# A change to a kernel

A Trainium2 kernel in raw Bass. Each change is traced through the code before it is run; then its result is given, and at the end why.

## The inputs

From the reference program:

~~~python
D_MODEL = 1024
BATCH = 1
SEQ = 512
DEPTH = 2
DEC_BATCH = 8
DEC_SEQ = 4
PAST_LEN = 2048
PAGE_SIZE = 128
N_EVEN = (DEPTH + 1) // 2
N_ODD = DEPTH // 2
WINDOW = 128
ATTN_HEADS = 8
KV_HEADS = 2
HEAD_DIM = 64
ATTN_WIDTH = ATTN_HEADS * HEAD_DIM
KV_WIDTH = KV_HEADS * HEAD_DIM
ROT_DIM = HEAD_DIM // 4
ROPE_THETA = 500000.0
S5_GROUP = 16
S5_WIDTH = D_MODEL // 2
S5_GROUPS = S5_WIDTH // S5_GROUP
S5_STATE = 64
EVEN_IN = ATTN_WIDTH + 2 * KV_WIDTH + S5_WIDTH
EVEN_MIX = ATTN_WIDTH + S5_WIDTH
ML_HEADS = 8
ML_DV = D_MODEL // ML_HEADS
ML_DK = ML_DV // 2
ML_CHUNK = 64
ML_QK = ML_HEADS * ML_DK
ML_WIDTH = ML_HEADS * ML_DV
ODD_IN = 2 * ML_QK + 2 * ML_WIDTH + 2 * ML_HEADS
D_FF = -(-8 * D_MODEL // (3 * 256)) * 256
EPS = 1e-6
kernel_name = 'hybrid_swa_s5_mlstm_step'
~~~

The reference program's inputs, by name, type and shape:

~~~text
x_prompt: float32 [1, 512, 1024]
x_sample: float32 [8, 4, 1024]
cache_k: float32 [1, 8, 128, 2, 64]
cache_v: float32 [1, 8, 128, 2, 64]
state_ssm_re: float32 [1, 8, 32, 64]
state_ssm_im: float32 [1, 8, 32, 64]
state_mlstm_c: float32 [1, 8, 8, 64, 128]
state_mlstm_n: float32 [1, 8, 8, 64]
state_mlstm_m: float32 [1, 8, 8]
norm_mix: float32 [2, 1024]
norm_ffn: float32 [2, 1024]
w_in_even: float32 [1, 1024, 1280]
q_norm: float32 [1, 64]
k_norm: float32 [1, 64]
attn_sinks: float32 [1, 8]
s5_a_re: float32 [1, 32, 64]
s5_a_im: float32 [1, 32, 64]
s5_log_dt: float32 [1, 32, 64]
s5_b_re: float32 [1, 32, 64, 16]
s5_b_im: float32 [1, 32, 64, 16]
s5_c_re: float32 [1, 32, 16, 64]
s5_c_im: float32 [1, 32, 16, 64]
s5_d: float32 [1, 32, 16]
s5_w_glu: float32 [1, 512, 512]
s5_b_glu: float32 [1, 512]
w_out_even: float32 [1, 1024, 1024]
w_in_odd: float32 [1, 1024, 3088]
ml_b_i: float32 [1, 8]
ml_b_f: float32 [1, 8]
ml_out_norm: float32 [1, 1024]
w_out_odd: float32 [1, 1024, 1024]
w_gate: float32 [2, 1024, 2816]
w_up: float32 [2, 1024, 2816]
w_down: float32 [2, 2816, 1024]
~~~

## The kernel

This version passes the check below. Parts that the changes do not touch are left out, as marked.

~~~python
import numpy as np
import concourse.bass as bass
from concourse import mybir
from concourse.alu_op_type import AluOpType as ALU
F32 = mybir.dt.float32
F32R = mybir.dt.float32r
ACT = mybir.ActivationFunctionType
AX = mybir.AxisListType
P = 128
D = 1024
DC = D // P
LP = 512
# ... lines 13 to 20 left out
QG = QH // KVH
# ... lines 22 to 33 left out
NEG = -1e30
# ... lines 35 to 37 left out
def constant_tables():
# ... lines 39 to 49 left out
    half = HD // 8
# ... lines 51 to 79 left out
    st = np.arange(LS)
    same = st[:, None] // NT == st[None, :] // NT
    cs = np.full((P, LS), NEG, f)
    cs[:LS] = np.where(same & (st[:, None] <= st[None, :]), 0, NEG)
    t["sample_causal"] = cs
# ... lines 85 to 113 left out
    def sync(self):
        for name, sem in self.open.items():
            self.eng.wait_ge(sem, self.count[name])
        self.open = {}
# ... lines 118 to 191 left out
def load_panels(K, sp, g, dmas, start=0, end=None):
# ... lines 193 to 207 left out
def split_lo(K, dve, g, s, i):
    dve.wait_ge(K.hi_ready[s], g.n[s] + i + 1)
    dve.tensor_tensor(K.wlo[s][:, 0:g.kc, :], K.wraw[s][:, 0:g.kc, :], K.whi[s][:, 0:g.kc, :].bitcast(F32),
                      ALU.subtract).then_inc(K.lo_ready[s], 1)
# ... lines 212 to 226 left out
        if after is not None and s in after.slots:
# ... lines 228 to 289 left out
def split_x_lo(K, dve, norm, chunks=range(DC)):
    for m in chunks:
        dve.wait_ge(K.sem("x_hi"), DC * norm + m + 1)
        dve.scalar_tensor_tensor(K.xl[:, m, :], K.resid[:, m, :], K.gains[:, norm, m:m + 1],
                                 K.xh[:, m, :].bitcast(F32), ALU.mult, ALU.subtract).then_inc(K.sem("x_lo"), 1)
def wait_x(K, pe, norm):
    return lambda k: pe.wait_ge(K.sem("x_lo"), DC * norm + k + 1)
def cmul(st, eng, s, out_r, out_i, ar, ai, br, bi, tmp):
    st(eng.tensor_tensor(out_r, ar, br, ALU.mult), s)
    st(eng.tensor_tensor(tmp, ai, bi, ALU.mult), s)
    st(eng.tensor_tensor(out_i, ar, bi, ALU.mult), s)
    st.sync()
    st(eng.tensor_tensor(out_r, out_r, tmp, ALU.subtract), s)
    st.sync()
    st(eng.tensor_tensor(tmp, ai, br, ALU.mult), s)
    st.sync()
    st(eng.tensor_tensor(out_i, out_i, tmp, ALU.add), s)
# ... lines 307 to 348 left out
def even_buffers(K):
    nc = K.nc
    B = K.ev = Product()
    r = Region(nc, K.scratch_at)
    area = r.at
    B.yh, B.yl = r("ev_yh", [P, DC, T], F32R), r("ev_yl", [P, DC, T], F32R)
    x = Region(nc, area)
    B.xs = Region(nc, area)("ev_xs", [P, 5, D])
    xi_at = x.at
    x_im = x("s5_x_i", [P, NPAIR, NSUB])
    B.X = [Region(nc, 24576 + 128 + T * 4)("s5_x_r", [P, NPAIR, NSUB]), x_im]
    e_at = x.at
    B.E = [x(f"s5_e_{c}", [P, NPAIR, P]) for c in "ri"]
    late = Region(nc, e_at)
    B.R = [late(f"s5_r_{c}", [P, NPAIR, NSUB]) for c in "ri"]
    B.decay = late("s5_decay", [P, NPAIR, NSUB])
    B.tp = late("s5_tp", [P, NPAIR, NSUB])
    B.rot = [x(f"s5_rot_{c}", [P, NPAIR, NSUB]) for c in "ri"]
    t_at = x.at
    B.f_tmp = x("s5_f_tmp", [P, NPAIR // 2, SUB + 1, S5H])
    B.XS = [x(f"s5_xs_{c}", [P, NPAIR, NB]) for c in "ri"]
# ... lines 370 to 372 left out
    B.kt, B.cos_q = late("s5_kt", [P, NPAIR // 4, P]), late("at_cos_q", [P, T])
    B.c_in = [early(f"s5_c_in_{c}", [P, 4, 2, S5P]) for c in "ri"]
    B.par_in = early("s5_par_in", [P, P])
    B.e_tmp = Region(nc, r.at)("s5_e_tmp", [P, NPAIR, SUB, S5H])
    B.proj = r("ev_proj", [P, NH // 2 + 1, T])
    f_at = r.at
    B.F = [r(f"s5_f_{c}", [P, NPAIR, SUB + 1, S5H]) for c in "ri"]
    g_at = r.at
    B.G = r("s5_g", [P, S5G, P])
    B.eb = [B.G[:, 0:NPAIR, :], B.G[:, NPAIR:2 * NPAIR, :]]
    u_at = r.at
    B.U = r("s5_u", [P, S5G, NB + NSUB + NB])
    early = Region(nc, u_at)
    B.b_in = [early(f"s5_b_in_{c}", [P, NPAIR, S5H]) for c in "ri"]
    B.gn = early("ev_gn", [4 * DC, P])
    h_at = r.at
    B.H = [r(f"s5_h_{c}", [P, NPAIR, NB + 1 + NSUB]) for c in "ri"]
    B.ub = Region(nc, h_at)("s5_ub", [P, 4, SUB * NS])
    early = Region(nc, h_at)
    B.junk, B.diag = early("ev_junk", [P, D]), early("ev_diag", [P, T])
    late = Region(nc, h_at)
    B.bbd = [late(f"s5_bbd_{c}", [P, NPAIR, 2 * S5H]) for c in "ri"]
    assert late.at <= r.at
    B.f_tmp2 = late("s5_f_tmp2", [P, NPAIR // 2, SUB + 1, S5H])
    assert late.at <= r.at
    B.pw = [r(f"s5_pw_{c}", [P, NPAIR, SUB + 1]) for c in "ri"]
    B.bb = [r(f"s5_bb_{c}", [P, NPAIR, S5H]) for c in "ri"]
    B.small, B.par = r("s5_small", [P, 18, NPAIR]), r("s5_par", [P, 3 * NPAIR])
    ct_at = r.at
    B.ct = [r(f"s5_ct_{c}", [P, NPAIR, S5H]) for c in "ri"]
    late = Region(nc, ct_at)
    B.h_nat = [late(f"s5_h_nat_{c}", [P, P]) for c in "ri"]
    B.fin_s = [late(f"s5_fin_s_{c}", [P, NB, NPAIR]) for c in "ri"]
    B.npw = r("s5_npw", [P, NPAIR, SUB + 1])
    B.fin_p, B.t8 = r("s5_fin_p", [P, 2, NPAIR]), r("s5_t8", [P, NPAIR, NB])
    B.d_in, B.b_glu = r("s5_d_in", [P, NPAIR // 4]), r("s5_b_glu_t", [P, 4])
    B.stat = r("ev_stat", [P, 5])
    B.g_qk, B.nsink, B.nsink_s = r("at_g_qk", [P, 2]), r("at_nsink", [P, QH]), r("at_nsink_s", [P, KVH])
    assert r.at <= 229368, r.at
    B.rot_tmp = K.ssum[:].rearrange("p t -> p t")[:, 0:LP].rearrange("p (j k) -> p j k", j=NPAIR)
    B.rot_w = K.sq[:, 0:5 * NPAIR].rearrange("p (x j a) -> p x j a", x=5, a=1)
    late = Region(nc, f_at)
    B.wg = late("s5_wg", [P, 4, 512])
    late = Region(nc, f_at + NPAIR * (SUB + 1) * S5H * 4)
    B.o_glu = [late(f"s5_o{x}", [P, T]) for x in range(2)]
    B.sg = [late(f"s5_sg{x}", [P, T]) for x in range(2)]
    assert late.at <= g_at
    B.up = [Region(nc, g_at + m * 4096)(f"s5_up{m}", [P, T]) for m in range(4)]
    y_at = [area + 4 * T * 4, area + 4 * T * 4 + 4096, area + 12 * T * 4, 24576 + 128 + T * 4]
    B.Y = [Region(nc, y_at[m])(f"s5_y{m}", [NS, SUB, P]) for m in range(4)]
    a = Region(nc, K.xh_at)
    B.kc, B.vc = a("at_kc", [P, NB, P]), a("at_vc", [P, NB, P])
    B.sband_in = Region(nc, a.at)("at_sband_in", [P, NB * WIN + LS])
    B.sband = a("at_sband", [P, NB * WIN + LS], F32R)
    B.qs, B.ptn = a("at_qs", [P, QG, LS]), [a(f"at_ptn{x}", [LS, P]) for x in range(2)]
    B.kc_in = Region(nc, a.at)("at_kc_in", [P, NB, P])
    B.pms = [a(f"at_ps{x}", [P, NB * WIN + LS]) for x in range(2)]
    B.pm = [Region(nc, a.at - 4224)("at_p0", [P, QG, 2 * P]), a("at_p1", [P, QG, 2 * P])]
    B.pts = [Region(nc, a.at + 4096 * x)(f"at_pts{x}", [P, NB, P]) for x in range(2)]
    B.pt = [a(f"at_pt{x}", [P, 2, 512]) for x in range(2)]
    assert a.at <= K.panels_at
    tails = [Region(nc, K.panels_at + n * FH * P * 4 + DC * P * 4) for n in range(6)]
    B.k_nat = [tails[0]("at_k_a", [P, 3, P]), tails[1]("at_k_b", [P, 2, P])]
    B.v_nat = [tails[2]("at_v_a", [P, 3, P]), tails[3]("at_v_b", [P, 2, P])]
    B.mx, B.nm = (tails[1]("at_" + n, [P, UN, QG]) for n in ("mx", "nm"))
    B.dk, B.es = (tails[3]("at_" + n, [P, UN, QG]) for n in ("dk", "es"))
    B.sw = [tails[4](f"at_swap_{n}", [P, P]) for n in "kq"]
    B.den, B.inv = tails[4]("at_den", [P, UN, QG]), tails[4]("at_inv", [P, 44])
    B.band_in = Region(nc, tails[5].at)("at_band_in", [P, 2 * P])
    B.band, B.identr = tails[5]("at_band", [P, 2 * P], F32R), tails[5]("at_identr", [P, P], F32R)
    tails = [Region(nc, K.panels_at + n * FH * P * 4 + DC * P * 4) for n in range(6)]
    B.c_sum, B.p_sum = tails[0]("s5_c_sum", [P, NPAIR, S5H]), tails[2]("s5_p_sum", [P, NPAIR, SUB + 1])
    B.b_dif, B.b_sum = (tails[n](f"s5_b_{m}", [P, NPAIR, S5H]) for n, m in ((1, "dif"), (3, "sum")))
    B.sq = Region(nc, 16512 + -(-K.places["head_back"][0] * 4 // 64) * 64)("at_sq", [P, T])
    B.u_d = nc.dram_tensor("u_scratch", [512, SUB * NS], F32, kind="Internal").ap()
    B.k_d = nc.dram_tensor("kernel_scratch", [S5H, S5G * P], F32, kind="Internal").ap()
def phase_even(K, block):
    nc, I, O, sem, ps, B = K.nc, K.I, K.O, K.sem, K.ps, K.ev
    proj, F, G, U, H, X, XS, E, R, rot, decay = B.proj, B.F, B.G, B.U, B.H, B.X, B.XS, B.E, B.R, B.rot, B.decay
    pw, npw, bb, ct, eb, sm = B.pw, B.npw, B.bb, B.ct, B.eb, small_rows(B.small)
# ... lines 453 to 455 left out
    S = {n: sem("e_" + n) for n in (
        "const", "par_in", "gn_in", "x_in0", "x_in1", "x_in2", "x_in3", "s5_in", "tab", "par_t", "gn_t", "gains", "small", "act", "x_t", "stat", "sln",
        "sinv", "diag", "bc", "rms", "c_t", "ct", "bb", "lam", "powers", "eb", "uz", "et", "e", "u_out", "u_in", "xpe", "xsb", "rot", "f", "f2", "ktp",
        "ktc", "ktd", "k_out", "idd", "zero", "g_in", "h_in", "h_t", "h0", "hz", "r", "scan", "h", "dec", "fin", "fin_t", "fin_sb", "hx",
        "bz", "ype", "ya", "yd", "yt", "up", "wg", "gelu", "glu", "sig", "o", "shi", "slo", "out", "misc",
        "cache", "band", "parts", "sq", "ssq", "ms", "rc", "inv", "swg", "vt", "v", "kct", "kc", "kt", "kn", "kb", "k", "swap", "qc", "cosg", "rs", "rope",
        "qs", "sc", "ns", "nm", "dk", "mx", "ex", "es", "den", "rd", "p", "t", "pa", "pd", "pv", "hi", "lo")}
# ... lines 463 to 482 left out
    def output_factors(half):
        js = slice(half * NPAIR // 2, (half + 1) * NPAIR // 2)
        sh = [P, NPAIR // 2, SUB + 1, S5H]
        return ([F[x][:, js] for x in range(2)],
                [ap[:, js].unsqueeze(2).broadcast_to(sh) for ap in (ct[0], ct[1], B.c_sum)],
                [ap[:, js].unsqueeze(3).broadcast_to(sh) for ap in (pw[0], npw, B.p_sum)])
# ... lines 489 to 494 left out
    def split_lo_of(dve, p):
        s, i = p % 2, p // 2
        dve.wait_ge(K.hi_ready[s], g.n[s] + i + 1)
        dve.tensor_tensor(K.wlo[s][:, 0:DC, :], K.wraw[s][:, 0:DC, :], K.whi[s][:, 0:DC, :].bitcast(F32),
                          ALU.subtract).then_inc(K.lo_ready[s], 1)
# ... lines 500 to 508 left out
        for n in tiles:
            eng.dma_start(B.k_d[:, n * 512:(n + 1) * 512], B.kt[n * S5H:(n + 1) * S5H].rearrange("p a x -> p (a x)"))                .then_inc(S["k_out"], 16)
    def kernel_to_g(eng, subs):
        kd_v = B.k_d.rearrange("h (g x) -> h g x", x=P)
        eng.wait_ge(S["k_out"], 128)
        eng.wait_ge(S["zero"], 2)
        for s in subs:
            row = SUB - 1 - s
            eng.dma_start(G[row * S5H:(row + 1) * S5H, :, s * S5H:P], kd_v[:, :, 0:P - s * S5H]).then_inc(S["g_in"], 16)
    @block.sync
    def _(sp):
        dmas = even_panel_dmas(K)
        def load(p):
            s, i = p % 2, p // 2
            if i:
                sp.wait_ge(K.lo_ready[s], g.n[s] + i)
            for dst, src in dmas(p):
                sp.dma_start(dst, src).then_inc(K.raw_ready[s], 16)
        x_v = I["x_prompt"][0].rearrange("(n p) d -> p n d", p=P)
        def quarter(n):
            sp.dma_start(B.xs[:, 0:4, n * 256:(n + 1) * 256], x_v[:, :, n * 256:(n + 1) * 256]).then_inc(S[f"x_in{n}"], 16)
        quarter(0)
        sp.dma_start(B.xs[0:LS, 4, :], I["x_sample"].rearrange("b t d -> (b t) d")).then_inc(S["x_in0"], 16)
        load(0)
        quarter(1)
        quarter(2)
        load(1)
        quarter(3)
        for x, nm_ in enumerate(("re", "im")):
            sp.dma_start(B.b_in[x][:], I["s5_b_" + nm_][0].rearrange("(j two) p h -> (two p) j h", two=2)).then_inc(S["s5_in"], 16)
            cv = I["s5_c_" + nm_][0].rearrange("g h p -> (g h) p").rearrange("(m q) p -> q m p", q=P)
            for two in range(2):
                sp.dma_start(B.c_in[x][:, :, two, :], cv).then_inc(S["s5_in"], 16)
        skip, last = K.places["head_back"], K.places["band"][0]
        sp.dma_start(K.cst[:, P:skip[0]], I["tables"][:, P:skip[0]]).then_inc(S["tab"], 16)
        sp.dma_start(K.cst[:, skip[1]:last], I["tables"][:, skip[1]:last]).then_inc(S["tab"], 16)
        sp.dma_start(B.band_in[:], K.table_dram("band")).then_inc(S["band"], 16)
        load(2)
        dv = I["s5_d"][0].rearrange("(m a two) h -> m two h a", m=4, two=2)
        for n in range(8):
            sp.dma_start(B.d_in[n * S5H:(n + 1) * S5H, :], dv[n // 2, n % 2], allow_slow_non_contiguous=True).then_inc(S["misc"], 16)
        sp.dma_start(B.b_glu[:], I["s5_b_glu"][0].rearrange("(m p) -> p m", p=P), allow_slow_non_contiguous=True)\
            .then_inc(S["misc"], 16)
        for x, n in enumerate(("q_norm", "k_norm")):
            for two in range(2):
                sp.dma_start(B.g_qk[rows(two), x:x + 1], I[n].rearrange("a d -> d a")).then_inc(S["misc"], 16)
        sp.dma_start(B.nsink[:], I["attn_sinks"][0].partition_broadcast(P)).then_inc(S["misc"], 16)
        sv = I["attn_sinks"].rearrange("a (kv c) -> a c kv", c=QG)
        for c in range(QG):
            sp.dma_start(B.nsink_s[c * LS:(c + 1) * LS, :], sv[0, c].partition_broadcast(LS),
                         allow_slow_non_contiguous=True).then_inc(S["misc"], 16)
        load(3)
        load(4)
        for m in range(4):
            taken(sp, m)
            sp.dma_start(B.u_d[m * P:(m + 1) * P, :], B.ub[:, m, :]).then_inc(S["u_out"], 16)
            if m < 3:
                load(5 + m)
# ... lines 567 to 574 stand in the diff
        load(10)
        load(11)
        kernel_out(sp, range(0, 8))
        kernel_to_g(sp, range(0, SUB))
        panel_ended(sp, 8)
        panel_ended(sp, 9)
        sp.dma_start(B.kc_in[:], I["cache_k"][0].rearrange("b w h d -> w b (h d)")).then_inc(S["cache"], 16)
        sp.dma_start(B.sband_in[:], K.table_dram("sample_band")).then_inc(S["cache"], 16)
        sp.dma_start(B.vc[:], I["cache_v"][0].rearrange("b w h d -> w b (h d)")).then_inc(S["cache"], 16)
        for o, x in ((9, "cache_k"), (10, "cache_v")):
            sp.dma_start(O[o][0, :, 0:WIN - NT], I[x][0, :, NT:WIN]).then_inc(S["out"], 16)
        sp.wait_ge(S["kn"], 3)
        sp.wait_ge(S["v"], 3)
        sp.dma_start(O[2][0, 0].rearrange("w h d -> w (h d)"), B.k_nat[1][:, 0, :]).then_inc(S["out"], 16)
        sp.dma_start(O[3][0, 0].rearrange("w h d -> w (h d)"), B.v_nat[1][:, 0, :]).then_inc(S["out"], 16)
        sp.wait_ge(S["ype"], 4)
        sp.dma_start(B.wg[:], I["s5_w_glu"][0].rearrange("(k p) n -> p k n", p=P)).then_inc(S["wg"], 16)
        def sample_out(b):
            for o, t in ((9, B.k_nat[1][b * NT:(b + 1) * NT, 1, :]), (10, B.v_nat[1][b * NT:(b + 1) * NT, 1, :])):
                sp.dma_start(O[o][0, b, WIN - NT:WIN].rearrange("w h d -> w (h d)"), t).then_inc(S["out"], 16)
        sp.wait_ge(S["fin_sb"], 3)
        fin_pt = B.t8[0:32].rearrange("p j b -> p (j b)")
        for x in range(2):
            sp.dma_start(O[4 + x][0, 0].rearrange("(j two) p -> j (two p)", two=2), fin_pt[16 * x:16 * x + 16, :]).then_inc(S["out"], 16)
            sp.dma_start(O[11 + x][0].rearrange("b (j two) p -> (b j) (two p)", two=2), B.h_nat[x][:]).then_inc(S["out"], 16)
        for p in range(12, EVEN_PANELS + 2):
            load(p)
            if p < 16:
                sample_out(2 * (p - 12))
                sample_out(2 * (p - 12) + 1)
        sp.wait_ge(S["out"], 16 * 24)
        sp.wait_ge(S["slo"], 4)
        odd_loads(K, sp)
    @block.tensor
    def _(pe):
        def panel(p, k0=0, k1=DC, a=(K.xh, K.xl), before=None, order=range(DC)):
            s, i = p % 2, p // 2
            if k0 == 0:
                pe.wait_ge(K.lo_ready[s], g.n[s] + i + 1)
                if p in (1, 2):
                    pe.wait_ge(sem("resid_prompt"), DC)
                    pe.wait_ge(sem("resid_sample"), DC)
                elif p:
                    taken(pe, {3: 0, 4: 1, EVEN_OUT: EVEN_OUT - 1, EVEN_OUT + 1: EVEN_OUT - 2}.get(p, p - 2))
            b = acc_bank(p)
            for n in range(k0, k1):
                k = order[n]
                if before is not None:
                    before(k)
                for w, x, start, stop in ((K.whi, a[0], n == 0, False), (K.whi, a[1], False, False),
                                          (K.wlo, a[0], False, n == DC - 1)):
                    for h in range(2):
                        ins = pe.matmul(ps[:, b + h, 0:HT], w[s][:, k, :], x[:, k, h * HT:(h + 1) * HT],
                                        start=start, stop=stop)
            if k1 == DC:
                ins.then_inc(K.panel_done[s], 1)
        pe.wait_ge(S["const"], 16)
        pe.wait_ge(S["gn_in"], 64)
# ... lines 633 to 643 left out
        x_chunk(0)
        pe.wait_ge(S["par_in"], 48)
        pe.transpose(ps[:, 0, 0:48], B.par_in[0:48, :], K.cst[0:48, 0:48]).then_inc(S["par_t"], 1)
        x_chunk(1)
        x_chunk(2)
        pe.wait_ge(S["small"], 1)
        pe.wait_ge(S["gains"], 1)
        def then_chunk(k):
            pe.wait_ge(sem("x_lo"), k + 1)
        for k in range(DC):
            panel(0, k, k + 1, before=then_chunk)
            if k + 3 < DC:
                x_chunk(k + 3)
        panel(1, 0, 4)
        pe.wait_ge(S["s5_in"], 96)
        for x in range(2):
            for m in range(4):
                ins = pe.transpose(ps[:, 6 + x, m * P:(m + 1) * P], B.c_in[x][:, m, :, :].rearrange("p a b -> p (a b)"), K.ident)
        ins.then_inc(S["c_t"], 1)
        panel(1, 4)
        panel(2, 0, 6)
        pe.wait_ge(S["diag"], 2)
        pe.wait_ge(S["ct"], 4)
        for n in range(4):
            pe.matmul(ps[:, 6, n * P:(n + 1) * P], K.ones[:], B.diag[:, n * P:(n + 1) * P], start=True, stop=True)
        pe.matmul(ps[:, 7, 0:LS], K.ones[0:LS, :], B.diag[0:LS, LP:T], start=True, stop=True).then_inc(S["bc"], 1)
        panel(2, 6)
        panel(3)
        panel(4, 0, 4)
        def inputs_by_row(k):
            x, b = k // 4, k % 4
            if k == 0:
                pe.wait_ge(S["eb"], 5)
                pe.wait_ge(S["rms"], 2)
                taken(pe, 2)
            if k >= 4:
                pe.wait_ge(S["e"], k - 3)
            for m in range(4):
                ins = pe.transpose(ps[:, 4 + b, m * P:(m + 1) * P], eb[x][:, 4 * b + m, :], K.ident)
            ins.then_inc(S["et"], 1)
        for k in range(4):
            inputs_by_row(k)
        panel(4, 4)
        panel(5, 0, 4)
        for k in range(4, 8):
            inputs_by_row(k)
        panel(5, 4)
        def increments(n):
            x, (j0, j1) = n // 3, PORTIONS[n % 3]
            if n == 0:
                pe.wait_ge(S["u_in"], 16 * SUB)
                pe.wait_ge(S["e"], 8)
            if n >= 2:
                pe.wait_ge(S["xsb"], 2 * (n - 1))
            for j in range(j0, j1):
                for two in range(2):
                    hp = slice(two * S5P, (two + 1) * S5P)
                    ins = pe.matmul(ps[hp, 5 + n % 2, (j - j0) * NS:(j - j0 + 1) * NS], E[x][:, j, hp], U[:, 2 * j + two, NB:NB + NS],
# ... lines 702 to 709 stand in the diff
                for x in range(2):
                    for m in range(4):
                        j = 4 * m + a
                        ins = pe.matmul(ps[m * LS:(m + 1) * LS, 5, a * P:(a + 1) * P], B.bbd[x][:, j, :],
                                        F[x][:, j, 0:SUB, :].rearrange("p a b -> p (a b)"), start=x == 0, stop=x == 1)
            ins.then_inc(S["ktp"], 1)
        def head_sums(n):
            c = NORMED[n]
            pe.wait_ge(S["sq"], n + 1)
            squares = cos if n else B.sq[:]
            for i in range(4):
                pe.matmul(ps[:, 4, 8 * n + 2 * i:8 * n + 2 * i + 2], squares[:, i * P:(i + 1) * P], cols[:, NH - 2:NH], start=True, stop=True)
            at, col = (0, 42) if n == 0 else (c * LS, 40)
            pe.matmul(ps[at:at + LS, 4, col:col + 2], squares[:, LP:T], cols[:, NH - 2:NH], start=True, stop=True).then_inc(S["ssq"], 1)
        def swapped(n):
            c, w = NORMED[n], B.sw[min(n, 1)]
            taken(pe, EVEN_ORDER.index(c))
            pe.matmul(ps[:, 7, :], w[:], proj[:, c, 0:LP], start=True, stop=True)
            pe.matmul(ps[:, 4, swapped_sample(n)], w[:], proj[:, c, LP:T], start=True, stop=True).then_inc(S["swap"], 1)
        def key_rows():
            pe.wait_ge(S["rope"], 1)
            pe.wait_ge(S["ms"], 2)
            for i in range(4):
                pe.transpose(ps[:, 7, i * P:(i + 1) * P], proj[:, 4, i * P:(i + 1) * P], K.ident)
            pe.transpose(ps[0:LS, 4, K_T], proj[:, 4, LP:T], K.ident).then_inc(S["kt"], 1)
        def key_columns():
            pe.wait_ge(S["kn"], 3)
            for i in range(4):
                pe.transpose(ps[:, 7, i * P:(i + 1) * P], nat(B.k_nat, i), K.ident)
            pe.transpose(ps[:, 4, K_B], B.k_nat[1][0:LS, 1, :], K.cst[0:LS, 0:LS]).then_inc(S["kb"], 1)
        def value_rows():
            for i in range(4):
                pe.transpose(ps[:, 7, i * P:(i + 1) * P], proj[:, 5, i * P:(i + 1) * P], K.ident)
            pe.transpose(ps[0:LS, 4, V_T], proj[:, 5, LP:T], K.ident).then_inc(S["vt"], 1)
        panel(6, 0, 2)
        pe.wait_ge(S["e"], 8)
        head_sums(0)
        pe.wait_ge(S["swg"], 2)
        swapped(0)
        panel(6, 2, 4)
        increments(0)
        panel(6, 4, 6)
        increments(1)
        panel(6, 6)
        increments(2)
        panel(7, 0, 2)
        increments(3)
        panel(7, 2, 4)
        increments(4)
        panel(7, 4, 6)
        increments(5)
        panel(7, 6)
        key_rows()
        panel(8, 0, 1)
        kernel_rows()
        panel(8, 1, 2)
        pe.wait_ge(S["kn"], 3)
        head_sums(1)
# ... lines 768 to 812 left out
        def values(u):
            i, hh = units[u]
            pe.wait_ge(S["pa"], u + 1)
            pe.wait_ge(S["pd"], u + 1)
# ... lines 817 to 889 left out
        def sample_transposes(kv):
            u = 8 + kv
            pe.wait_ge(S["p"], u + 1)
            if kv:
                pe.wait_ge(S["pa"], u)
                pe.wait_ge(S["pd"], u)
# ... lines 896 to 901 left out
        def sample_values(kv):
            u = 8 + kv
            pe.wait_ge(S["pa"], u + 1)
            pe.wait_ge(S["pd"], u + 1)
# ... lines 906 to 964 left out
    def _(act):
# ... lines 966 to 1011 left out
            act.activation(v, v, ACT.Exp, scale=-0.5).then_inc(S["sinv"], 1)
        act.wait_ge(S["c_t"], 1)
        for x in range(2):
            cp = ps[:, 6 + x, :].rearrange("p (j two h) -> p j two h", two=2, h=S5H)
            for two in range(2):
                hp = slice(two * S5P, (two + 1) * S5P)
                act.copy(ct[x][hp, :, :], cp[hp, :, two, :]).then_inc(S["ct"], 1)
        split_hi_of(act, 3)
        act.wait_ge(S["bc"], 1)
        act.copy(K.rstd[:, 0:LP], ps[:, 6, :]).then_inc(S["rms"], 1)
        act.copy(K.rstd[:, LP:T], ps[:, 7, 0:LS]).then_inc(S["rms"], 1)
        split_hi_of(act, 4)
        split_hi_of(act, 5)
        def take_inputs(k):
            act.wait_ge(S["et"], k + 1)
            act.copy(E[k // 4][:, 4 * (k % 4):4 * (k % 4) + 4, :].rearrange("p a b -> p (a b)"), ps[:, 4 + k % 4, :])\
                .then_inc(S["e"], 1)
        act.wait_ge(S["diag"], 2)
        for k in range(4):
            take_inputs(k)
        split_hi_of(act, 6)
        for k in range(4, 8):
            take_inputs(k)
        u_rows(act, range(SUB // 2, SUB))
        split_hi_of(act, 7)
        def squared(n):
            c = NORMED[n]
            taken(act, EVEN_ORDER.index(c))
            if n == 1:
                act.wait_ge(S["rope"], 1)
                act.wait_ge(S["cosg"], 2)
            elif n:
                act.wait_ge(S["ssq"], n)
            act.activation(cos if n else B.sq[:], proj[:, c, :], ACT.Square).then_inc(S["sq"], 1)
        def take_increments(n):
            x, (j0, j1) = n // 3, PORTIONS[n % 3]
            act.wait_ge(S["xpe"], n + 1)
            if n == 0:
                act.wait_ge(S["rot"], 1)
            v = ps[:, 5 + n % 2, 0:(j1 - j0) * NS].rearrange("p (j c) -> p j c", c=NS)
            act.copy(X[x][:, j0:j1, :], v[:, :, 0:NSUB]).then_inc(S["xsb"], 1)
            act.copy(XS[x][:, j0:j1, :], v[:, :, NSUB:NS]).then_inc(S["xsb"], 1)
        squared(0)
        take_increments(0)
        act.wait_ge(S["ms"], 2)
        act.wait_ge(S["rc"], 2)
        act.activation(B.inv[:, 0:8], B.inv[:, 0:8], ACT.Sqrt).then_inc(S["inv"], 1)
        act.activation(B.inv[0:LS, 42:44], B.inv[0:LS, 42:44], ACT.Sqrt).then_inc(S["inv"], 1)
        take_increments(1)
        take_increments(2)
        split_hi_of(act, 8)
        act.wait_ge(S["band"], 16)
        act.copy(B.band[:], B.band_in[:]).then_inc(S["parts"], 1)
        act.copy(B.identr[:], K.ident).then_inc(S["parts"], 1)
        for n in range(3, 6):
            take_increments(n)
        act.wait_ge(S["bz"], 2)
        act.wait_ge(S["eb"], 1)
        for x in range(2):
# ... lines 1071 to 1077 stand in the diff
        split_hi_of(act, 9)
        act.wait_ge(S["ktp"], 1)
        act.copy(B.kt[:].rearrange("p a x -> p (a x)"), ps[:, 5, :]).then_inc(S["ktc"], 1)
        squared(2)
        act.wait_ge(S["kb"], 1)
        act.copy(proj[:, 4, 0:LP], ps[:, 7, :]).then_inc(S["k"], 1)
        act.copy(proj[:, 4, LP:T], ps[:, 4, K_B]).then_inc(S["k"], 1)
        act.wait_ge(S["vt"], 1)
        act.copy(B.v_nat[0][:].rearrange("p n x -> p (n x)"), ps[:, 7, 0:3 * P]).then_inc(S["v"], 1)
        act.copy(B.v_nat[1][:, 0, :], ps[:, 7, 3 * P:4 * P]).then_inc(S["v"], 1)
        act.copy(B.v_nat[1][0:LS, 1, :], ps[0:LS, 4, V_T]).then_inc(S["v"], 1)
        act.wait_ge(S["h_t"], 1)
        act.wait_ge(S["ktp"], 1)
        for x in range(2):
            act.copy(H[x][:, :, 0:NB].rearrange("p j b -> p b j"), ps[:, 6, x * P:(x + 1) * P].rearrange("p (b j) -> p b j", b=NB))\
                .then_inc(S["h0"], 1)
        split_hi_of(act, 10)
        squared(3)
        split_hi_of(act, 11)
        squared(4)
        act.wait_ge(S["rc"], 3)
        act.activation(B.inv[:, 8:42], B.inv[:, 8:42], ACT.Sqrt, scale=1.0 / HD).then_inc(S["inv"], 1)
        def exps(u):
            act.wait_ge(S["nm"], u + 1)
            if u < 8:
                i, hh = units[u]
                ks = keys(u)
                if u >= 2:
                    act.wait_ge(S["t"], u - 1)
                for cc in range(2):
                    for kv in range(2):
                        src = ps[:, 2 * ((u + 1) % 2) + kv, :].rearrange("p (c k) -> p c k", c=2)[:, cc, ks]
                        at = 8 + 8 * (2 * hh + cc) + 2 * i + kv
                        ins = act.activation(pm[u % 2][:, 2 * cc + kv, ks], src, ACT.Exp, scale=B.inv[:, at:at + 1],
                                             bias=nm[:, u, 2 * cc + kv:2 * cc + kv + 1], accum_out=den[:, u, 2 * cc + kv:2 * cc + kv + 1])
                ins.then_inc(S["ex"], 1)
                n = QG
            else:
                kv = u - 8
                act.wait_ge(S["t"], 7 + kv)
                for x, (lo, hi) in enumerate(((0, 512), (512, 1024), (1024, 1056))):
                    ins = act.activation(B.pms[kv][:, lo:hi], ps[:, ((0, 1, 2), (3, 5, 6))[kv][x], 0:hi - lo], ACT.Exp,
                                         scale=B.inv[:, 40 + kv:41 + kv], bias=nm[:, u, 0:1], accum_out=den[:, u, x:x + 1])
                ins.then_inc(S["ex"], 1)
                n = 1
            act.wait_ge(S["dk"], u + 1)
            act.activation(es[:, u, 0:n], dk[:, u, 0:n], ACT.Exp).then_inc(S["es"], 1)
        def take_probs(u):
            if u < 8:
                act.wait_ge(S["t"], u + 1)
                ks = slice(0, 512) if units[u][0] else slice(256, 512)
                act.copy(pt[u % 2][:, 0, ks], ps[:, 4, ks]).then_inc(S["pa"], 1)
                return
            kv = u - 8
            act.wait_ge(S["t"], u + 1)
            act.copy(B.ptn[kv][:], ps[0:LS, 2, P:2 * P])
            act.copy(B.pts[kv][:, 0:4, :].rearrange("p b w -> p (b w)"), ps[:, 4, :]).then_inc(S["pa"], 1)
        def high_out(u):
# ... lines 1136 to 1193 left out
    def _(dve):
        st = Steps(dve)
# ... lines 1196 to 1200 left out
        def angles():
# ... lines 1202 to 1207 left out
            st(dve.tensor_scalar(sm("k"), sm("k"), ROUND, None, ALU.subtract), s)
# ... lines 1209 to 1228 left out
        def scales():
# ... lines 1230 to 1246 left out
            st(dve.tensor_tensor(sm("ci"), sm("ci"), sm("t2"), ALU.subtract), s)
# ... lines 1248 to 1302 left out
        st(dve.tensor_tensor(B.b_dif[:], bb[1][:], bb[0][:], ALU.subtract), sb)
# ... lines 1304 to 1308 left out
        se = S["eb"]
        sh = [P, NPAIR, SUB, S5H]
        ev = [eb[x].rearrange("p j (s h) -> p j s h", h=S5H) for x in range(2)]
        pb = [ap[:, :, 0:SUB].unsqueeze(3).broadcast_to(sh) for ap in (pw[0], pw[1], B.p_sum)]
        bv = [ap[:].unsqueeze(2).broadcast_to(sh) for ap in (bb[0], B.b_dif, B.b_sum)]
        dve.wait_ge(S["sinv"], 2)
        dve.wait_ge(S["const"], 16)
        dve.tensor_tensor(B.diag[:, 0:LP].rearrange("p (n c) -> p n c", n=4), K.ident.unsqueeze(1).broadcast_to([P, 4, P]),
                          B.stat[:, 0:4].unsqueeze(2).broadcast_to([P, 4, P]), ALU.mult).then_inc(S["diag"], 1)
        dve.tensor_scalar(B.diag[0:LS, LP:T], K.ident[0:LS, 0:LS], B.stat[0:LS, 4:5], None, ALU.mult).then_inc(S["diag"], 1)
        dve.wait_ge(S["powers"], 1)
        dve.tensor_tensor(ev[0], pb[2], bv[0], ALU.mult).then_inc(se, 1)
        split_lo_of(dve, 3)
        dve.tensor_tensor(ev[1], pb[0], bv[1], ALU.mult).then_inc(se, 1)
        evac(0)
        evac(1)
        dve.wait_ge(se, 2)
        dve.tensor_tensor(ev[1], ev[1], ev[0], ALU.add).then_inc(se, 1)
        split_lo_of(dve, 4)
        dve.tensor_tensor(B.e_tmp[:], pb[1], bv[2], ALU.mult).then_inc(se, 1)
        evac(2)
        dve.wait_ge(se, 4)
        dve.tensor_tensor(ev[0], ev[0], B.e_tmp[:], ALU.subtract).then_inc(se, 1)
        panel_end(3)
        dve.wait_ge(S["tab"], 32)
        dve.wait_ge(S["misc"], 16 * 18)
        for x in range(2):
            dve.tensor_scalar(B.sw[x][:], swap, B.g_qk[:, 1 - x:2 - x], None, ALU.mult).then_inc(S["swg"], 1)
        dve.tensor_scalar(B.nsink[:], B.nsink[:], -1.0, None, ALU.mult).then_inc(S["ns"], 1)
        dve.tensor_scalar(B.nsink_s[:], B.nsink_s[:], -1.0, None, ALU.mult).then_inc(S["ns"], 1)
        dve.tensor_scalar(B.b_glu[:], B.b_glu[:], 0.5, None, ALU.mult).then_inc(S["ns"], 1)
        dve.wait_ge(S["et"], 4)
        dve.memset(G[:, 0:NPAIR, :], 0.0).then_inc(S["zero"], 1)
        panel_end(4)
        dve.wait_ge(S["et"], 8)
        dve.memset(G[:, NPAIR:2 * NPAIR, :], 0.0).then_inc(S["zero"], 1)
        panel_end(5)
        def norm(src, rws, cs, k):
            dve.tensor_scalar(B.inv[rws, cs], src, 1.0 / HD, EPS, ALU.mult, ALU.add).then_inc(S["ms"], 1)
            dve.wait_ge(S["ms"], k)
            dve.reciprocal(B.inv[rws, cs], B.inv[rws, cs]).then_inc(S["rc"], 1)
        def rotated(n):
            dve.wait_ge(S["swap"], n + 1)
            dve.tensor_tensor(B.sq[:, 0:LP], ps[:, 7, :], sin[:, 0:LP], ALU.mult)
            dve.tensor_tensor(B.sq[:, LP:T], ps[:, 4, swapped_sample(n)], sin[:, LP:T], ALU.mult).then_inc(S["rs"], 1)
        def rope(n):
            c = NORMED[n]
            dve.wait_ge(S["sq"], n + 1)
            if n:
                dve.wait_ge(S["cosg"], 2)
                dve.tensor_tensor(proj[:, c, :], proj[:, c, :], B.cos_q[:], ALU.mult).then_inc(S["qc"], 1)
            else:
                dve.scalar_tensor_tensor(proj[:, c, :], proj[:, c, :], B.g_qk[:, 1:2], cos, ALU.mult, ALU.mult).then_inc(S["qc"], 1)
            dve.wait_ge(S["qc"], n + 1)
            dve.wait_ge(S["rs"], n + 1)
            dve.tensor_tensor(proj[:, c, :], proj[:, c, :], B.sq[:], ALU.add).then_inc(S["rope"], 1)
        rotated(0)
        rope(0)
        norm(ps[:, 4, 0:8], slice(0, P), slice(0, 8), 1)
        norm(ps[0:LS, 4, 42:44], slice(0, LS), slice(42, 44), 2)
# ... lines 1369 to 1387 stand in the diff
        dve.tensor_tensor(heads(B.k_nat[0][:].rearrange("p n x -> p (n x)"), 6), heads(ps[:, 7, 0:3 * P], 6),
                          iv[:, 0:6].unsqueeze(2).broadcast_to([P, 6, HD]), ALU.mult).then_inc(S["kn"], 1)
        dve.tensor_tensor(heads(B.k_nat[1][:, 0, :], 2), heads(ps[:, 7, 3 * P:4 * P], 2), iv[:, 6:8].unsqueeze(2).broadcast_to([P, 2, HD]),
                          ALU.mult).then_inc(S["kn"], 1)
        dve.tensor_tensor(heads(B.k_nat[1][0:LS, 1, :], 2), heads(ps[0:LS, 4, K_T], 2),
                          B.inv[0:LS, 42:44].unsqueeze(2).broadcast_to([LS, 2, HD]), ALU.mult).then_inc(S["kn"], 1)
        sr, t = S["r"], B.tp[:]
        dve.wait_ge(S["xsb"], 12)
        dve.wait_ge(S["rot"], 1)
        st(dve.tensor_tensor(R[0][:], X[0][:], rot[0][:], ALU.mult), sr)
        st(dve.tensor_tensor(t, X[1][:], rot[1][:], ALU.mult), sr)
        st(dve.tensor_tensor(R[1][:], X[1][:], rot[0][:], ALU.mult), sr)
        split_lo_of(dve, 9)
        rotated(1)
        rope(1)
        st.sync()
        st(dve.tensor_tensor(R[0][:], R[0][:], t, ALU.add), sr)
        st.sync()
        st(dve.tensor_tensor(t, X[0][:], rot[1][:], ALU.mult), sr)
        id4, idd = B.t8[:, 0:2, :].rearrange("p a b -> p (a b)"), B.t8[:, 2:10, :].rearrange("p (a x) b -> p a (x b)", a=4)
        dve.tensor_reduce(id4, K.ident.rearrange("p (x h) -> p h x", h=S5H), AX.X, ALU.add).then_inc(S["idd"], 1)
        dve.wait_ge(S["idd"], 1)
        dve.tensor_tensor(idd, id4.unsqueeze(1).broadcast_to([P, 4, S5H]), B.d_in[:].unsqueeze(2).broadcast_to([P, 4, S5H]), ALU.mult)\
            .then_inc(S["idd"], 1)
        dve.wait_ge(S["idd"], 2)
        dve.wait_ge(S["ktc"], 1)
        dve.tensor_tensor(B.kt[:, :, 0:S5H], B.kt[:, :, 0:S5H], idd, ALU.add).then_inc(S["ktd"], 1)
        st.sync()
        st(dve.tensor_tensor(R[1][:], R[1][:], t, ALU.subtract), sr)
        st.sync()
        fl = lambda ap: ap.rearrange("p j c -> p (j c)")
        dve.wait_ge(S["dec"], 2)
        rotated(2)
        rope(2)
        evac(8)
        for x in range(2):
            st(dve.tensor_tensor_scan(fl(X[x][:]), fl(decay[:]), fl(R[x][:]), 0.0, ALU.mult, ALU.add), sr)
        st.sync()
        evac(9)
        h = [H[x][:, :, NB + 1:NB + 1 + NSUB] for x in range(2)]
        st(dve.tensor_tensor(R[0][:], X[0][:], rot[0][:], ALU.mult), sr)
        rotated(3)
        rope(3)
        st(dve.tensor_tensor(t, X[1][:], rot[1][:], ALU.mult), sr)
        st(dve.tensor_tensor(R[1][:], X[1][:], rot[0][:], ALU.mult), sr)
        st.sync()
        dve.wait_ge(S["ktp"], 1)
        dve.tensor_tensor(h[0], R[0][:], t, ALU.subtract).then_inc(S["h"], 1)
        rotated(4)
        rope(4)
        dve.wait_ge(S["h"], 1)
        st(dve.tensor_tensor(t, X[0][:], rot[1][:], ALU.mult), sr)
        st(dve.memset(H[0][:, :, NB:NB + 1], 0.0), S["hz"])
        st(dve.memset(H[1][:, :, NB:NB + 1], 0.0), S["hz"])
        dve.wait_ge(S["ssq"], 5)
        norm(ps[:, 4, 8:42], slice(0, P), slice(8, 42), 3)
        st.sync()
        dve.tensor_tensor(h[1], R[1][:], t, ALU.add).then_inc(S["h"], 1)
        def maxima(u):
# ... lines 1447 to 1476 left out
            dve.tensor_tensor(du, nu, ns, ALU.subtract).then_inc(S["dk"], 1)
# ... lines 1478 to 1496 left out
        def take_probs(u):
            dve.wait_ge(S["t"], u + 1)
            if u < 8:
# ... lines 1500 to 1502 left out
                dve.tensor_copy(pt[u % 2][:, 1, ks], ps[:, 7, ks]).then_inc(S["pd"], 1)
            else:
                dve.tensor_copy(B.pts[u - 8][:, 4:8, :].rearrange("p b w -> p (b w)"), ps[:, 7, :]).then_inc(S["pd"], 1)
        def low_out(u):
            dve.wait_ge(S["hi"], u + 1)
            if u < 8:
                i, hh = units[u]
                cs, ts, src = slice(2 * hh, 2 * hh + 2), slice(i * P, (i + 1) * P), ps[:, 4, 0:2 * P].rearrange("p (c t) -> p c t", c=2)
            else:
                cs, ts, src = slice(0, QG), slice(LP, T), ps[:, 2, 0:P].rearrange("p (c t) -> p c t", c=QG)
            dve.tensor_tensor(B.yl[:, cs, ts], src, B.yh[:, cs, ts].bitcast(F32), ALU.subtract).then_inc(S["lo"], 1)
# ... lines 1514 to 1538 left out
        def low_s5(m):
            dve.wait_ge(S["shi"], m + 1)
            dve.scalar_tensor_tensor(perm(B.yl[:, 4 + m, 0:LP], SUB, NSUB), natural(B.o_glu[m % 2], 0, LP, SUB, NSUB), 0.5,
                                     perm(B.yh[:, 4 + m, 0:LP].bitcast(F32), SUB, NSUB), ALU.mult, ALU.subtract)
            dve.scalar_tensor_tensor(perm(B.yl[:, 4 + m, LP:T], NT, NB), natural(B.o_glu[m % 2], LP, T, NT, NB), 0.5,
                                     perm(B.yh[:, 4 + m, LP:T].bitcast(F32), NT, NB), ALU.mult, ALU.subtract).then_inc(S["slo"], 1)
# ... lines 1545 to 1576 left out
                split_lo_of(dve, 6 + u)
        normed(8)
        glu_out(3)
        low_s5(3)
        take_probs(8)
        maxima(9)
        normed(9)
        take_probs(9)
        low_out(8)
        for c in range(DC):
            evac(EVEN_OUT + c)
            if c < DC - 1:
                split_lo_of(dve, EVEN_OUT + c + 2)
            split_wide_lo(K, dve, 1, c)
        split_lo_of(dve, EVEN_PANELS + 1)
    @block.gpsimd
    def _(pool):
        st = Steps(pool)
        s = S["scan"]
        sr = sem("e_pool")
        w = [B.rot_w[:, x] for x in range(2)]
        v = [B.rot_w[:, 2 + x] for x in range(2)]
        tq = B.rot_w[:, 4]
        pool.wait_ge(S["act"], 4)
        st(pool.tensor_copy(w[0], sm("wr").unsqueeze(2)), sr)
        st(pool.tensor_copy(w[1], sm("wi").unsqueeze(2)), sr)
        st.sync()
        for k in range(3):
            cmul(st, pool, sr, *v, *w, *w, tq)
            w, v = v, w
        pool.wait_ge(S["lam"], 2)
        st(pool.memset(pw[0][:, :, 0:1], 1.0), sr)
        st(pool.memset(pw[1][:, :, 0:1], 0.0), sr)
        st(pool.tensor_copy(pw[0][:, :, 1:2], sm("lr").unsqueeze(2)), sr)
        st(pool.tensor_copy(pw[1][:, :, 1:2], sm("li").unsqueeze(2)), sr)
        st.sync()
        for n in (1, 2, 4):
            a = [pw[x][:, :, 1:n + 1] for x in range(2)]
            wb = [pw[x][:, :, n:n + 1].broadcast_to([P, NPAIR, n]) for x in range(2)]
            cmul(st, pool, sr, pw[0][:, :, n + 1:2 * n + 1], pw[1][:, :, n + 1:2 * n + 1], *a, *wb, B.rot_tmp[:, :, 0:n])
        pool.tensor_tensor(B.p_sum[:], pw[0][:], pw[1][:], ALU.add).then_inc(S["powers"], 1)
        st(pool.tensor_tensor(npw[:], pw[0][:], pw[1][:], ALU.subtract), sr)
        st.sync()
        st(pool.memset(rot[0][:, :, 0:1], 1.0), sr)
        st(pool.memset(rot[1][:, :, 0:1], 0.0), sr)
        st(pool.tensor_copy(rot[0][:, :, 1:2], w[0]), sr)
        st(pool.tensor_copy(rot[1][:, :, 1:2], w[1]), sr)
        st.sync()
        n = 1
        while n < NSUB - 1:
            k = min(n, NSUB - 1 - n)
            a = [rot[x][:, :, 1:k + 1] for x in range(2)]
            wb = [rot[x][:, :, n:n + 1].broadcast_to([P, NPAIR, k]) for x in range(2)]
            cmul(st, pool, sr, rot[0][:, :, n + 1:n + 1 + k], rot[1][:, :, n + 1:n + 1 + k], *a, *wb, B.rot_tmp[:, :, 0:k])
            n += k
        pool.memset(K.sq[:, 0:1], 0.0).then_inc(S["rot"], 1)
        pool.wait_ge(S["u_out"], 64)
        for x in range(2):
# ... lines 1635 to 1652 stand in the diff
        pool.wait_ge(S["rope"], 5)
        pool.tensor_copy(B.qs[:], proj[:, 0:QG, LP:T]).then_inc(S["qs"], 1)
        pool.wait_ge(S["fin"], 4)
        pool.wait_ge(S["yt"], 4)
        clear_squares(K, pool, 1)
        for c in range(DC):
            taken(pool, EVEN_OUT + c)
            square_chunk(K, pool, c, c)
LOW = 92
WIDE = HT + LOW
def high_part(t):
    return t[:, 0:2 * WIDE].rearrange("p (a t) -> p a t", a=2)[:, :, 0:HT]
def low_parts(t):
    return t[:, 0:2 * WIDE].rearrange("p (a t) -> p a t", a=2)[:, :, HT:WIDE], t[:, 2 * WIDE:2 * T]
def multiply_wide(K, pe, g, a, before_chunk=None, second=None):
    def body(i):
        for s in g.slots:
            pe.wait_ge(K.lo_ready[s], g.n[s] + i + 1)
            pe.wait_ge(K.acc_free[s], g.n[s] + i)
            for k in range(g.kc):
                if before_chunk is not None and s == g.slots[0] and isinstance(i, int):
                    before_chunk(k)
                if second is not None and s == g.slots[1] and isinstance(i, int) and k == 2:
                    second()
                first, last = k == 0, k == g.kc - 1
                for h in range(2):
                    pe.matmul(K.ps[:, 2 * s + h, 0:WIDE], K.whi[s][:, k, :], a[:, k, h * WIDE:(h + 1) * WIDE], start=first, stop=False)
                pe.matmul(K.ps[:, 4 + s, 0:2 * T - 2 * WIDE], K.whi[s][:, k, :], a[:, k, 2 * WIDE:2 * T], start=first, stop=last)
                for h in range(2):
                    ins = pe.matmul(K.ps[:, 2 * s + h, 0:HT], K.wlo[s][:, k, :], a[:, k, h * WIDE:h * WIDE + HT], start=False, stop=last)
            ins.then_inc(K.panel_done[s], 1)
    peeled = int(before_chunk is not None)
    if peeled:
        body(0)
    loop(pe, peeled, g.pairs, body)
def split_wide_hi(K, act, norm, m):
    act.activation(high_part(K.xx[:, m, :]), halves(K.resid[:, m, :]), ACT.Copy, scale=K.gains[:, norm, m:m + 1])\
        .then_inc(K.sem("x_hi"), 1)
def split_wide_lo(K, dve, norm, m):
    dve.wait_ge(K.sem("x_hi"), DC * norm + m + 1)
    pair, rest = low_parts(K.xx[:, m, :])
    high, x, gain = high_part(K.xx[:, m, :]).bitcast(F32), K.resid[:, m, :], K.gains[:, norm, m:m + 1]
    two = lambda ap: ap[:, 0:2 * LOW].rearrange("p (a t) -> p a t", a=2)
    dve.scalar_tensor_tensor(pair, two(x), gain, two(high[:, 0, :]), ALU.mult, ALU.subtract)
    dve.scalar_tensor_tensor(rest[:, 0:HT - 2 * LOW], x[:, 2 * LOW:HT], gain, high[:, 0, 2 * LOW:HT], ALU.mult, ALU.subtract)
    dve.scalar_tensor_tensor(rest[:, HT - 2 * LOW:], x[:, HT:T], gain, high[:, 1, :], ALU.mult, ALU.subtract)\
        .then_inc(K.sem("x_lo"), 1)
def split_between(K, eng, g, split, evac, late, after, peeled):
    def body(i):
        for s in g.slots:
            evac(s, i)
            split(K, eng, g, s, i + 1)
            late(s, i)
    for i in range(peeled):
        body(i)
    loop(eng, peeled, g.pairs - 1, body)
    for s in g.slots:
        evac(s, g.pairs - 1)
        split(K, eng, after, s, 0)
        late(s, g.pairs - 1)
def phase_ffn(K, block, layer, g_first=None):
# ... lines 1714 to 1727 left out
    for half in range(2):
# ... lines 1729 to 1776 left out
        for half in range(2):
# ... lines 1778 to 1799 left out
        for half in range(2):
# ... lines 1801 to 1815 left out
    def _(dve):
# ... lines 1817 to 1837 left out
        for half in range(2):
# ... lines 1839 to 1859 left out
            def late(s, i):
# ... lines 1861 to 1863 left out
                if s == su:
                    dve.wait_ge(hid_hi, n + i + 1)
                    if wide[half]:
# ... lines 1867 to 1869 left out
                        dve.tensor_tensor(pair, up[:, 0:2 * LOW].rearrange("p (a t) -> p a t", a=2),
                                          high[:, 0, 0:2 * LOW].rearrange("p (a t) -> p a t", a=2), ALU.subtract)
                        dve.tensor_tensor(rest[:, 0:HT - 2 * LOW], up[:, 2 * LOW:HT], high[:, 0, 2 * LOW:HT], ALU.subtract)
                        dve.tensor_tensor(rest[:, HT - 2 * LOW:], up[:, HT:T], high[:, 1, :], ALU.subtract).then_inc(hid_lo, 1)
                    else:
                        dve.tensor_tensor(chunk(hl, i), up[:], chunk(hh, i).bitcast(F32), ALU.subtract).then_inc(hid_lo, 1)
# ... lines 1876 to 1883 left out
        for half in range(2):
# ... lines 1885 to 1962 left out
def odd_buffers(K):
    nc = K.nc
    B = K.ml = Product()
    r = Region(nc, K.scratch_at)
    B.proj = r("projo", [P, 24, T])
    gates_at = r.at
    B.gates = r("gates", [MH, 2, T])
    B.yh = Region(nc, K.scratch_at + 8 * T * 4)("ml_yh", [P, DC, T], F32R)
    B.yl = Region(nc, K.scratch_at + 16 * T * 4)("ml_yl", [P, DC, T], F32R)
    at = {x: r.at + n * T * 4 for n, x in enumerate("elbmrcw")}
    B.e, B.lf, B.cum, B.m, B.rr, B.cc, B.wi = (r(f"ml_g_{x}", [MH, T]) for x in "elbmrcw")
    B.rh = Region(nc, at["e"])("ml_g_rh", [MH, LP], F32R)
    B.rl = Region(nc, at["l"])("ml_g_rl", [MH, LP], F32R)
# ... lines 1976 to 2007 left out
    B.den, B.sqs, B.tmp = (late(f"ml_{x}", [P, MH, LS]) for x in ("den", "sqs", "tmp"))
# ... lines 2009 to 2049 left out
def phase_odd(K, block):
# ... lines 2051 to 2055 left out
    S = {n: sem("ml_" + n) for n in (
# ... lines 2057 to 2059 left out
        "l3", "dcp", "den", "sqs", "msq", "dsqs", "vars", "rss", "tmp", "os", "kscs", "kscm", "dn", "nf", "np", "nt", "nout",
# ... lines 2061 to 2081 left out
    def split_lo_of(dve, p):
        s, i = p % 2, p // 2
        dve.wait_ge(K.hi_ready[s], n0[s] + i + 1)
        dve.tensor_tensor(K.wlo[s][:, 0:DC, :], K.wraw[s][:, 0:DC, :], K.whi[s][:, 0:DC, :].bitcast(F32),
                          ALU.subtract).then_inc(K.lo_ready[s], 1)
# ... lines 2087 to 2124 left out
    def _(pe):
# ... lines 2126 to 2373 left out
        def sample_states(j):
# ... lines 2375 to 2377 left out
            elif j:
                pe.wait_ge(S["tmp"], 1)
# ... lines 2380 to 2524 left out
    def _(dve):
# ... lines 2526 to 2560 left out
        st(dve.scalar_tensor_tensor(lf[:], f, 0.0, e[:], ALU.min, ALU.subtract), s)
# ... lines 2562 to 2571 left out
        st(dve.tensor_tensor(rr[:], cum[:], m[:], ALU.subtract), s)
        st(dve.tensor_tensor(cc[:], ig, cum[:], ALU.subtract), s)
# ... lines 2574 to 2581 left out
        dve.tensor_tensor(B.rl[:], rr[:, 0:LP], B.rh[:].bitcast(F32), ALU.subtract).then_inc(S["parts"], 1)
# ... lines 2583 to 2707 left out
        dve.tensor_tensor(flat(B.tmp), ps[:, 6, 0:2 * P], flat(B.ems), ALU.mult).then_inc(S["tmp"], 1)
        dve.wait_ge(S["tmp"], 1)
        gv = B.gain[:].rearrange("p (j two) -> p two j", two=2)
        vs = by_parity(proj[:, 8:16, :], LP, T)
        for two in range(2):
            dve.tensor_tensor(vs[:, two], B.tmp[:, 4 * two:4 * two + 4, :], gv[:, two, :].unsqueeze(2).broadcast_to([P, 4, LS]),
# ... lines 2714 to 2720 left out
        def out_lo(h):
            dve.wait_ge(S["yhi"], h + 1)
            dve.tensor_tensor(B.yl[:, h, :], proj[:, 16 + h, :], B.yh[:, h, :].bitcast(F32), ALU.subtract).then_inc(S["ylo"], 1)
# ... lines 2724 to 2798 left out
~~~

## The check

Each version is built for the chip and then run in the instruction-level simulator with its race detector on. The run must end, and the outputs must be finite and agree with the reference within bounds. A version can fail by a data race, a semaphore race, a deadlock, NaN or inf, wrong values, a read of memory that it has not written, or a refusal by the build. The simulator fills memory that was never written with NaN and refuses most reads of bytes that still belong to an earlier tile.

## Change 1, to the kernel above

~~~diff
--- before.py
+++ after.py
@@ -567,8 +567,7 @@
         u_rows(sp, range(0, SUB // 2))
         load(8)
         load(9)
-        sp.wait_ge(S["f"], 1)
-        sp.wait_ge(S["f2"], 5)
+        sp.wait_ge(S["f2"], 10)
         for x, nm_ in enumerate(("re", "im")):
             sp.dma_start(B.h_nat[x][:], I["state_ssm_" + nm_][0].rearrange("b (j two) p -> (b j) (two p)", two=2))\
                 .then_inc(S["h_in"], 16)
@@ -702,8 +701,7 @@
                                     start=True, stop=True)
             ins.then_inc(S["xpe"], 1)
         def kernel_rows():
-            pe.wait_ge(S["f"], 1)
-            pe.wait_ge(S["f2"], 5)
+            pe.wait_ge(S["f2"], 10)
             pe.wait_ge(S["hx"], 4)
             pe.wait_ge(S["xsb"], 12)
             for a in range(4):
@@ -1071,7 +1069,7 @@
             for two in range(2):
                 hp = slice(two * S5P, (two + 1) * S5P)
                 act.copy(B.bbd[x][hp, :, two * S5H:(two + 1) * S5H], bb[x][hp]).then_inc(S["hx"], 1)
-        act.wait_ge(S["f"], 1)
+        act.wait_ge(S["f2"], 5)
         act.wait_ge(S["misc"], 16 * 18)
         act.activation(B.cos_q[:], cos, ACT.Copy, scale=B.g_qk[:, 0:1]).then_inc(S["cosg"], 1)
         squared(1)
@@ -1369,19 +1367,25 @@
         dve.wait_ge(S["u_out"], 64)
         dve.wait_ge(S["ct"], 4)
         dve.wait_ge(S["cosg"], 1)
-        f, (ca, cb, cs), (p0, pd, ps_) = output_factors(1)
         sf = S["f2"]
-        dve.tensor_tensor(f[0], cs, p0, ALU.mult).then_inc(sf, 1)
-        dve.tensor_tensor(f[1], ca, pd, ALU.mult).then_inc(sf, 1)
-        dve.tensor_tensor(B.f_tmp2[:], cb, ps_, ALU.mult).then_inc(sf, 1)
+        def output_products(half, tmp):
+            f, (ca, cb, cs), (p0, pd, ps_) = output_factors(half)
+            dve.tensor_tensor(f[0], cs, p0, ALU.mult).then_inc(sf, 1)
+            dve.tensor_tensor(f[1], ca, pd, ALU.mult).then_inc(sf, 1)
+            dve.tensor_tensor(tmp[:], cb, ps_, ALU.mult).then_inc(sf, 1)
+        def output_sums(half, tmp):
+            f = output_factors(half)[0]
+            dve.wait_ge(sf, 5 * half + 3)
+            dve.tensor_tensor(f[1], f[1], f[0], ALU.subtract).then_inc(sf, 1)
+            dve.wait_ge(sf, 5 * half + 4)
+            dve.tensor_tensor(f[0], f[0], tmp[:], ALU.subtract).then_inc(sf, 1)
+        output_products(0, B.f_tmp)
+        output_sums(0, B.f_tmp)
+        output_products(1, B.f_tmp2)
         panel_end(6)
-        dve.wait_ge(sf, 3)
-        dve.tensor_tensor(f[1], f[1], f[0], ALU.subtract).then_inc(sf, 1)
-        dve.wait_ge(sf, 4)
-        dve.tensor_tensor(f[0], f[0], B.f_tmp2[:], ALU.subtract).then_inc(sf, 1)
+        output_sums(1, B.f_tmp2)
         evac(7)
         dve.wait_ge(S["kt"], 1)
-        dve.wait_ge(S["f"], 1)
         dve.wait_ge(S["inv"], 2)
         heads = lambda ap, n: ap.rearrange("p (n d) -> p n d", d=HD)
         iv = B.inv[:, 0:8]
@@ -1635,18 +1639,7 @@
             pool.memset(B.bbd[x][:], 0.0).then_inc(S["bz"], 1)
         pool.wait_ge(S["ct"], 4)
         pool.tensor_tensor(B.c_sum[:], ct[0][:], ct[1][:], ALU.add).then_inc(S["cosg"], 1)
-        pool.wait_ge(S["eb"], 5)
-        pool.wait_ge(S["cosg"], 1)
         st.open = {}
-        pool.wait_ge(S["powers"], 1)
-        f, (ca, cb, cs), (p0, pd, ps_) = output_factors(0)
-        st(pool.tensor_tensor(f[0], cs, p0, ALU.mult), sr)
-        st(pool.tensor_tensor(f[1], ca, pd, ALU.mult), sr)
-        st(pool.tensor_tensor(B.f_tmp[:], cb, ps_, ALU.mult), sr)
-        st.sync()
-        st(pool.tensor_tensor(f[1], f[1], f[0], ALU.subtract), sr)
-        st.sync()
-        pool.tensor_tensor(f[0], f[0], B.f_tmp[:], ALU.subtract).then_inc(S["f"], 1)
         pool.wait_ge(S["xpe"], 6)
         pool.memset(decay[:, :, 0:1], 0.0).then_inc(S["dec"], 1)
         pool.tensor_copy(decay[:, :, 1:NSUB], sm("m8").unsqueeze(2).broadcast_to([P, NPAIR, NSUB - 1])).then_inc(S["dec"], 1)
~~~

### Trace

1. The hunks, in order.
- SP: waits `f` 1 and `f2` 5 before the `B.h_nat` loads become one wait `f2` 10.
- PE `kernel_rows`: the same replacement, before matmuls that read `F` and `B.bbd` and write bank 5.
- ACT: the wait before the write of `B.cos_q` changes from `f` 1 to `f2` 5.
- DVE: both halves of the output factors are now formed here, with `B.f_tmp` for half 0 and `B.f_tmp2` for half 1. `f2` runs to 10, and the wait `f` 1 before `k_nat` goes.
- Pool: the half-0 block goes, with waits `eb` 5, `cosg` 1, `powers` 1, two `st.sync()` and the increment of `f`.

2. The values of `f2`. Only DVE increments it in the printed lines. `output_products(0)` gives 1, 2, 3. `output_sums(0)` waits 5*0+3 = 3, subtracts (4), waits 4, subtracts (5). `output_products(1)` gives 6, 7, 8. `output_sums(1)` waits 8 (9), then 9 (10). The total of 10 matches SP and PE. Can ACT's 5 be met by other increments? The wait for 4 stands before the fifth, so the first four are done; the sixth follows the fifth on the same queue, which the Trainium skill states is strict FIFO for VectorE. The value 5 therefore means that half 0 is finished.

3. The arithmetic of half 0. Pool did `f0 = cs*p0`, `f1 = ca*pd`, `tmp = cb*ps_`, then `f1 -= f0`, `f0 -= tmp`. DVE does the same sequence, with `f0` read for `f1` before it is overwritten, since the wait for 4 stands between. `tmp` is all of `B.f_tmp`, `[P, NPAIR // 2, SUB + 1, S5H]`, the shape of `F[x][:, js]`. The operands are SBUF, fp32, at partition 0, so no quadrants differ, and half 1 already used the same forms on DVE. They are legal.

4. The inputs of half 0 on DVE. `ct`: `dve.wait_ge(S["ct"], 4)` covers all four ACT copies. `c_sum`: Pool's `cosg` increment, awaited by `dve.wait_ge(S["cosg"], 1)`. Could ACT's `cosg` increment meet that wait instead? ACT's comes after `f2` 5, which comes after this DVE wait, so only Pool's can.
`pw` and `p_sum`: DVE waited `powers` 1 earlier. `npw` is written after `powers`; is it covered? Pool has `st(pool.tensor_tensor(npw...), sr)` followed by `st.sync()`, and `c_sum` is issued later, so `cosg` 1 implies that `npw` has landed.

5. The lost wait `eb` 5. On DVE, `e_tmp` and `ev` are its own earlier instructions. Are they complete? PE's `inputs_by_row(0)` waits `eb` 5 before it increments `et`, and DVE waited `et` 4 and 8 before the `G` memsets. That chain closes it.

6. The bytes of `f_tmp`. It comes after `rot` in `x`, 8*9*16*4 = 4608 bytes; `XS` follows it. Lines 370 to 372 are left out, but the sizes suggest that `c_in` (2*2048) plus `par_in` (512) = 4608 share this space, and `kt` (2048) plus `cos_q` (2176) = 4224 too. If so: could DVE overwrite `c_in` before PE has read it? `c_t` comes on the last of the eight transposes; ACT waits for it before `ct`, and DVE waits `ct` 4. `par_in` is read by an earlier PE transpose, and PE matmuls complete in program order. The new tenants: `cos_q` is written after `f2` 5, when `f_tmp` has been read for the last time. `kt` is written after `ktp`, which comes after PE's `f2` 10.

7. Other buffers freed by `f`. `h_nat` stands on `ct`; every read of `ct` is among the products, and SP waits for 10. `k_nat[0]` stands on `c_sum` (`tails[0]`); the DVE write follows `output_sums(1)`, which waited for 8, so both reads of `c_sum` are complete. `k_nat[1]` is on `b_dif`, whose reads ended by `eb` 5. `v_nat[0]` is on `p_sum`; ACT writes it after its wait `ktp` 1, hence after `f2` 10. `f_tmp2` shares `ub` and `H`; DVE still waits `u_out` 64 first, and ACT's `H` writes come after `ktp`.

8. Pool after the removal. It goes on sooner to `pool.wait_ge(S["xpe"], 6)`, then writes `decay`, over `E`. The sixth `increments` is PE's last read of `E`, so the bytes are free. Does the read of `sm("m8")` lose its ordering with the `eb` wait? `xpe` needs `e` 8, from `et`, from `eb` 5; the DVE scales precede that, so the edge survives. The removed `st` calls advanced `sr`, but the remaining Pool lines make no later `st` call, and `st.open = {}` stays. Earlier Pool operations on `rot_tmp` are unaffected.

9. Is there a cycle? Before `f2` 5, DVE waits for `swap`, `sq`, `qc`, `rs`, `ms`, `u_out`, `ct` and `cosg` 1. Pool's `cosg` needs `u_out` 64 and `ct` 4, not `f2`. ACT reaches its wait for 5 after `squared(0)`, the increments, `split_hi_of(act, 8)`, `bz` 2 and `hx`; DVE's norms (`ms`, `rc`) come before the products, so ACT gets past `inv`.
Then `panel_end(6)` on DVE needs panel 6 and presumably ACT's high part of panel 8, which ACT does before waiting on `f2`. PE issues panels 6, 7 and the first part of 8 before `kernel_rows` waits for 10, and DVE's `kt` wait needs only `key_rows`, issued earlier. SP issues `load(8)` and `load(9)` before its wait. Nothing on the way to 10 waits for something behind 10. The body of `panel_end` is left out, but its place relative to the sums of half 1 is unchanged.

10. The name `f`. No printed line still waits for `S["f"]`: the SP, PE, ACT and DVE waits are all replaced or removed. Later DVE use of the outer `f`, `ca` or `p0` is not seen in the printed lines. `sf` remains in the outer scope, so both helpers find it.

11. Weighing. No fault was found. The riskiest new access is DVE's write and read of `B.f_tmp`, in bytes that `c_in` held and `cos_q` takes next; `dve.wait_ge(S["ct"], 4)` closes the front and `act.wait_ge(S["f2"], 5)` the back. What remains open is only a left-out wait on `f`. The forecast is that the version passes.

Verdict before the run: it passes the check (chance of passing: 90 in 100).

### Result

The version passed the check.

## Why change 1 passed

A near version deadlocked:

~~~text
DeadlockException: Deadlock detected!
simulate(): machine quiescent with 45 timeline(s) still parked — deadlock:
  core 0 I-1186: parked on SemWait { wait: SyncWait { sync_type: semaphore, id: 154, ant_name: Some("e_h_in"), wait_mode: sem_ge_imm, wait_value: Some(32), wait_reg: None }, receive_overhead_ns: 29 }
  core 0 I-1203: parked on DeviceAc
~~~

From that version to this one:

~~~diff
--- before.py
+++ after.py
@@ -568,6 +568,5 @@
         load(8)
         load(9)
-        sp.wait_ge(S["f"], 1)
-        sp.wait_ge(S["f2"], 5)
+        sp.wait_ge(S["f2"], 10)
         for x, nm_ in enumerate(("re", "im")):
             sp.dma_start(B.h_nat[x][:], I["state_ssm_" + nm_][0].rearrange("b (j two) p -> (b j) (two p)", two=2))\
~~~

The change removes the only printed increment of `f`: Pool's last subtract, `.then_inc(S["f"], 1)`. Any wait on `f` left behind would then park its engine for ever. The printed waits stood in four places, and all are gone: SP and `kernel_rows` wait `f2` 10, ACT waits `f2` 5, and DVE's wait is dropped because DVE now forms both halves itself.

The near version kept `sp.wait_ge(S["f"], 1)` before the loop that loads `B.h_nat`. SP can never pass it, so the two loads that raise `h_in` by 16 each are never issued. The message shows the consequence: I-1186 parked on `e_h_in` with value 32. The printed part names the waiter downstream, not SP's own wait; that the root is the orphaned `f` follows from the one hunk that separates the versions.

The new value is also right. DVE counts 1 to 5 for half 0 and 6 to 10 for half 1, so 10 means that every read of `ct` is over before `h_nat` takes its bytes. Half 0 is safe on DVE because `ct` 4 and Pool's `cosg` 1 stand before it, and `f2` 5 guards `cos_q`. The deciding rule comes from the code: a wait needs an increment that is still issued.

On a chip. No chip run of this version is shown, and a pass in the simulator leaves that open.

The trace in hindsight. The forecast was right. Step 10 decided it, by listing the SP, PE, ACT and DVE waits on `f` and finding none left; step 2 gave the count of 10 that SP and PE wait for instead, and step 9 found no cycle on the way to 10. The near version confirms that one such wait left behind, here on SP, is enough to deadlock. One statement in step 7 is false: not every read of `ct` is among the products, since Pool's `c_sum` add reads both halves of it too; DVE's wait for `cosg` 1 before the products orders that read before `f2` 10, so the conclusion stands. Step 6 rested on left-out lines for where `c_in` and `cos_q` lie, and step 9 assumed the body of `panel_end`. The pass settles the doubt about a left-out wait that `f` must meet, and the placement doubt only as far as this simulator run reaches.

To carry over. When work moves to another engine and its semaphore loses its only increment, find every wait on that semaphore on all engines, DMA queues included, and recount the value that each replacement wait needs.
